# A change to a kernel

A Trainium2 kernel in Tile. Each change is traced through the code before it is run; then its result is given, and at the end why.

## The inputs

From the reference program:

~~~python
D_MODEL = 1024
BATCH = 1
SEQ = 128
DEPTH = 2
DEC_BATCH = 1
DEC_SEQ = 512
PAST_LEN = 128
GRID_W = 64
N_EVEN = (DEPTH + 1) // 2
N_ODD = DEPTH // 2
NA_HEADS = 8
NA_HEAD_DIM = 64
NA_WIDTH = NA_HEADS * NA_HEAD_DIM
NA_ROWS_MAX = 8
NA_COLS = 16
RPB_ROWS = 2 * NA_ROWS_MAX - 1
RPB_COLS = 2 * NA_COLS - 1
LRU_WIDTH = 512
LRU_BLOCKS = 8
LRU_BLOCK = LRU_WIDTH // LRU_BLOCKS
LRU_C = 8.0
CONV_WIDTH = 4
CONV_PAD_L = 2
CONV_PAD_R = 1
DIFF_HEADS = 8
DIFF_HEAD_DIM = 64
DIFF_WIDTH = DIFF_HEADS * 2 * DIFF_HEAD_DIM
EVEN_IN = 4 * NA_WIDTH + 2 * LRU_WIDTH
EVEN_OUT = NA_WIDTH + LRU_WIDTH
ODD_IN = 4 * DIFF_WIDTH
ROPE_BASE = 10000.0
Q_BLOCK = 128
EPS = 1e-6
NEG_INF = -1e30
kernel_name = 'hybrid_natten_rglru_diffattn_prefix_step'
~~~

The reference program's inputs, by name, type and shape:

~~~text
x_prompt: float32 [1, 128, 1024]
x_sample: float32 [1, 512, 1024]
c: float32 [1, 1024]
cache_na_k: float32 [1, 1, 128, 8, 64]
cache_na_v: float32 [1, 1, 128, 8, 64]
state_lru: float32 [1, 1, 2, 512]
cache_diff_k: float32 [1, 1, 128, 8, 128]
cache_diff_v: float32 [1, 1, 128, 8, 128]
c_ctx: float32 [1024]
e_norm: float32 [1, 1024]
e_ada_w: float32 [1, 1024, 3072]
e_ada_b: float32 [1, 3072]
e_w_in: float32 [1, 1024, 3072]
e_rpb: float32 [1, 8, 15, 31]
e_conv_w: float32 [1, 4, 512]
e_conv_b: float32 [1, 512]
e_lru_wa: float32 [1, 2, 8, 64, 64]
e_lru_ba: float32 [1, 2, 512]
e_lru_wx: float32 [1, 2, 8, 64, 64]
e_lru_bx: float32 [1, 2, 512]
e_lru_lam: float32 [1, 2, 512]
e_w_out: float32 [1, 1024, 1024]
o_norm: float32 [1, 1024]
o_ada_w: float32 [1, 1024, 3072]
o_ada_b: float32 [1, 3072]
o_w_in: float32 [1, 1024, 4096]
o_lq1: float32 [1, 64]
o_lk1: float32 [1, 64]
o_lq2: float32 [1, 64]
o_lk2: float32 [1, 64]
o_sub_g: float32 [1, 128]
o_w_out: float32 [1, 1024, 1024]
final_norm: float32 [1024]
~~~

## The kernel

This version passes the check below. Parts that the changes do not touch are left out, as marked.

~~~python
import heapq
import math
from contextlib import ExitStack
import numpy as np
import concourse.bass as bass
import concourse.tile as tile
from concourse import mybir
F32 = mybir.dt.float32
F32R = mybir.dt.float32r
BF16 = mybir.dt.bfloat16
AF = mybir.ActivationFunctionType
ALU = mybir.AluOpType
AX = mybir.AxisListType
PSUM = bass.MemoryType.PSUM
DRAM = bass.MemoryType.DRAM
D = 1024
KT = 8
LAT = 512
CTX = 128
TOK = LAT + CTX
HALF = TOK // 2
NB = LAT - HALF
XL = LAT + CTX + 4
CO = LAT + 4
EPS = 1e-6
NEG = -1e30
LAM_INIT = 0.8 - 0.6 * math.exp(-0.3)
KINDS = (0, 1, 1, 2)
KEYS = ((0, 64), (64, 128), (192, 128), (320, 64))
LAG_E1 = (2.13, 0.0)
LAG_E2 = (0.2, 3.75)
LAG_E3 = (3.85, 1.06)
LAG_O = (1.0, 0.98)
POOL = {"E3": ("dq",), "O": ("dq", "dk", "dg", "owv")}
LRU_ORD = "xb0 xb1 xb2 gb2 xb3 gb3 oa0 oa1"
E1_LAG = (0.61, 2.33)
E1_POS = ((5.6, 9.37, 5.86, 9.32), (5.6, 8.65, 5.53, 9.8), (5.6, 9.94, 5.43, 8.71), (5.6, 7.76, 5.87, 9.64))
NA_POS = ((0.57, 1.11, 2.07, 2.86, 3.64, 6.37, 7.05, 9.1, 8.8, 11.2, 11.3), (0.0, 1.2, 1.63, 2.96, 3.54, 6.2, 8.05, 9.79, 9.0, 11.2, 11.49))
NC_POS = (0.0, 2.65, 3.88, 7.23)
XB_LAG = 1.75
E2_LAG = (0.84, 0.95)
LRU_LAG = (2.22, 2.75, 4.76, 1.79)
LRU_POS = ((5.43, 7.09, 12.95, 1.17, 4.57, 11.4), (9.56, 15.86, 22.29, 1.05, 4.52, 10.27), (22.46, 30.62, 40.4, 0.89, 4.71, 6.55), (36.01, 41.87, 45.82, 1.42, 5.01, 9.55))
E3_POS = (13.96, 18.75, 24.98, 30.16, 35.55)
E3_LAG = (2.41, 0.67, 2.35, 1.34, 1.21, 1.04, 1.0)
NORM_LAG = (2.48, 4.7, 6.0, 1.67, 3.15, 0.81, 0.71)
OD_SCORE = (0.0, 1.88, 4.14, 6.01)
OD_COMB = (6.24, 10.33)
OD_TR = (14.63, 18.01, 21.14)
OD_PV = (19.6, 22.14, 24.1)
OD_END = (24.9, 5.33, 25.66)
OD_LAG = (4.35, 5.89, 6.5, 0.45)
OD_CTX = (3.82, 1.94, 1.4)
OD_LAST = (19.0, 25.0, 27.76, 25.29, 24.9)
# ... lines 55 to 60 stand in the diff
    V, S, G, PE, SP = nc.vector, nc.scalar, nc.gpsimd, nc.tensor, nc.sync
    A, B = slice(0, 64), slice(64, 128)
    ROWS = (A, B)
    def sbuf(stack, name, **kw):
        return stack.enter_context(tc.tile_pool(name=name, bufs=1, reuse_waits="tile", **kw))
    class Psum:
        def __init__(self, stack, name, **bufs):
            self.pools = {
                tag: stack.enter_context(tc.tile_pool(name=f"{name}_{tag}", bufs=n, space=PSUM, reuse_waits="tile"))
                for tag, n in bufs.items()
            }
        def __call__(self, tag, name, shape=(128, 512)):
            return self.pools[tag].tile(list(shape), F32, tag=tag, name=name)
    const = ctx.enter_context(tc.tile_pool(name="const", bufs=1))
    main = ctx.enter_context(tc.tile_pool(name="main", bufs=1))
    wp = ctx.enter_context(tc.tile_pool(name="wp", bufs=3))
    dram = ctx.enter_context(tc.tile_pool(name="dram", bufs=1, space=DRAM))
    spill = dram.tile([5, 128, D], F32, tag="spill", name="spill")
    spill2 = dram.tile([5, 128, D], F32, tag="spill2", name="spill2")
    def cload(name, shape, eng=G):
        t = const.tile(list(shape), F32, tag=name, name=name)
        eng.dma_start(t, I[name])
        return t
    def split(hi, lo, src, lag=0.0, eng=V, done=None):
        S.copy(hi, src)
        after(lag, lambda: (eng.tensor_tensor(lo, src, hi.bitcast(F32), ALU.subtract), done and done()))
# ... lines 87 to 100 stand in the diff
                self.loaded += 1
        def split(self, n, lag=0.0):
            while self.done <= min(n, len(self.todo) - 1) and self.done != self.hold:
                self.load(self.done)
                src, shape, name, pool, bufs = self.todo[self.done]
                pool = self.pools.get(pool, pool) if isinstance(pool, str) else pool
                if callable(pool):
                    hi, lo = pool()
# ... lines 109 to 114 stand in the diff
                    split(hi[:, c], lo[:, c], st[:, c], lag, eng, lambda n=self.done: put("w", n))
                self.ready[self.done] = (hi, lo)
                self.done += 1
                self.load(self.done + 1)
        def get(self, n):
            self.split(n)
            need(("w", n))
            return self.ready[n]
        def ahead(self, n):
            z = self.phase
            self.split(n + 1, globals()["LAG_" + z][0])
            after(globals()["LAG_" + z][1], lambda: self.split(n + 2, globals()["LAG_" + z][0]))
    W = Weights()
    clock = {"now": None, "side": [], "n": 0}
    def at(pos, fn):
        clock["n"] += 1
        heapq.heappush(clock["side"], (pos, clock["n"], fn))
    def after(lag, fn):
        if clock["now"] is None or not lag:
            fn()
        else:
            at(clock["now"] + lag, fn)
    def run(fill, side=()):
        clock["now"] = 0.0
        for pos, fn in side:
            at(pos, fn)
        q = clock["side"]
# ... lines 142 to 146 left out
        while q:
            clock["now"], _, fn = heapq.heappop(q)
# ... lines 149 to 155 left out
    def put(*key):
        emitted[key] = emitted.get(key, 0) + 1
    def need(*keys, n=1):
        for key in keys:
            assert emitted.get(key, 0) >= n, key
# ... lines 161 to 167 left out
    SP.dma_start(cvec, I["cvec"])
# ... lines 169 to 178 left out
    S.activation(th, cvec, AF.Tanh, scale=0.5)
    sc = const.tile([128, KT, 32], F32, tag="csilu", name="csilu")
    V.scalar_tensor_tensor(sc, th, 1.0, cvec, ALU.add, ALU.mult)
# ... lines 182 to 186 left out
    u0, u1, u2, u3, ch, cn = (const.tile([128, 8], F32, tag=f"u{n}", name=f"u{n}") for n in range(6))
    def lru_consts():
        ops = [
# ... lines 190 to 192 left out
            lambda: V.tensor_scalar(u3, lam, -1.0, 0.0, ALU.mult, ALU.max),
# ... lines 194 to 197 left out
            lambda: V.memset(u2, 1.0 / 19.0),
        ]
        for n in range(8, -1, -1):
            ops += [lambda: V.tensor_tensor(u2, u2, u1, ALU.mult), lambda n=n: V.tensor_scalar_add(u2, u2, 1.0 / (2 * n + 1))]
        return ops + [
# ... lines 203 to 209 stand in the diff
    oT = main.tile([128, KT, TOK], F32, tag="oT", name="oT")
    def rms(xt, pool, name):
        junk = pool.tile([128, D], BF16, tag="junk", name="junk" + name)
        ssq = pool.tile([128, 1], F32, tag="ssq", name="ssq" + name, bufs=4)
        S.activation(junk, xt, AF.Square, accum_out=ssq)
        v = pool.tile([128, 1], F32, tag="var", name="var" + name, bufs=4)
        V.tensor_scalar(v, ssq, 1.0 / D, EPS, ALU.mult, ALU.add)
        r = pool.tile([128, 1], F32, tag="rstd", name="rstd" + name, bufs=4)
        G.tensor_tensor(r, v, mhalf, ALU.pow)
        return r
    xsrc = [I["xs"][128 * t : 128 * t + 128, :] for t in range(4)] + [I["xp"]]
    Vhl = [vp.tile([128, 8, 128], F32R, tag=f"Vhl{t}", name=f"Vhl{t}") for t in range(5)]
    Vc = vp.tile([128, 512], F32, tag="Vc", name="Vc")
    wv_id = [W.add(I["e_wv"][q], [128, 2, 512], f"wv{q}") for q in range(4)]
    xn = []
    def ada_load(L, j, pool, bufs):
        sts = []
        for q in range(2):
            st = pool.tile([128, 4, 256], F32, tag="ast", name=f"ast{L}{j}{q}", bufs=bufs)
            SP.dma_start(st, I[f"{L}_ada_w"][j, q])
            sts.append(st)
        return sts
    def ada_mod(L, j, sts):
# ... lines 233 to 238 left out
        S.copy(msb, pa[:, 0:256])
        return msb
    def ada_fin(L, j, msb, pre=None):
# ... lines 242 to 249 left out
        V.tensor_scalar(M[:, j, 0:2], p2[:, 0:2], adab[L][:, 2 * j : 2 * j + 1], None, ALU.add)
        V.tensor_scalar(M[:, j, 2:4], p2[:, 2:4], adab[L][:, 2 * j + 1 : 2 * j + 2], normg[L][:, j : j + 1], ALU.add, ALU.mult)
        return p2
    ast = {0: ada_load("e", 0, zp, 6)}
    for t in range(5):
        xt = zp.tile([128, D], F32, tag=f"x{t}", name=f"x{t}")
        SP.dma_start(xt, xsrc[t])
# ... lines 257 to 271 left out
        for _ in range(n):
# ... lines 273 to 297 left out
    def e0_v(j, tiles):
        wh, wl = W.get(wv_id[j // 2])
# ... lines 300 to 314 left out
    for j in range(KT):
        if j % 2 == 0:
            W.load(j // 2 + 1)
# ... lines 318 to 323 left out
        if j % 2 == 1 and j + 1 < KT:
            W.split(j // 2 + 1)
# ... lines 326 to 333 left out
    def wcol(wname, idx, name):
        return W.add(I[wname][idx], [128, KT, 128], name)
# ... lines 336 to 339 left out
            wid[f"q{i + 1}"] = wcol("e_w", i + 1, f"q{i + 1}")
            wid[f"k{i + 1}"] = wcol("e_w", 5 + i, f"k{i + 1}")
    for i in range(2):
        wid[f"gb{i}"] = wcol("e_w", 16 + i, f"gb{i}")
    order_e2 = [(w[:2], int(w[2])) for w in LRU_ORD.split()]
# ... lines 345 to 354 stand in the diff
        src = vps[t].rearrange("p (h d) -> p h d", d=64)
        S.copy(Vhl[t][:, :, 0:64], src)
        V.tensor_tensor(Vhl[t][:, :, 64:128], src, Vhl[t][:, :, 0:64].bitcast(F32), ALU.subtract)
    S.copy(Vc, vps[4])
    SP.dma_start(O["na_v"], Vc)
    e0.close()
    e1 = ExitStack()
    ep = sbuf(e1, "e1")
    ps = Psum(e1, "e1", pj=3, s=2, t=2, o=1)
    def proj(n, name, evac):
        cur = {}
        def task(hb, kt):
            if kt == 0:
                cur["ps"] = ps("pj", f"{name}_{hb}")
            wh, wl = W.get(n)
            c = slice(HALF * hb, HALF * hb + HALF)
            mm3(cur["ps"][:, 0:HALF], wh[:, kt], wl[:, kt], hT_hi[:, kt, c], hT_lo[:, kt, c], kt == 0, kt == KT - 1)
            if hb == 0 and kt == 1:
                W.ahead(n)
# ... lines 374 to 376 left out
    def proj_raw(pool, n, name, scale, tag, done):
        st = {}
        def evac(hb, pp):
# ... lines 380 to 382 left out
            else:
# ... lines 384 to 386 left out
                done(st["raw"], st["cx"])
        return proj(n, name, evac)
    def proj_silu(pool, n, name, done, out=None, tag="sgt"):
        st = {"sg": out}
        def evac(hb, pp):
            if hb == 0 and out is None:
# ... lines 393 to 395 left out
            V.scalar_tensor_tensor(st["sg"][:, HALF * hb : HALF * hb + HALF], t, 1.0, pp[:, 0:HALF], ALU.add, ALU.mult)
            if hb == 1:
                done(st["sg"])
# ... lines 399 to 412 left out
        tiles = [pool.tile([128, 2, n], F32R, tag=f"{name}{b}", name=f"{name}{b}") for b in range(2)]
# ... lines 414 to 436 left out
        st = pool.tile(list(shape), F32, tag=tag, name=name + "_st")
# ... lines 438 to 450 left out
    def window(k, t):
        w0, step = KEYS[t]
# ... lines 453 to 462 left out
    def biases(h):
# ... lines 464 to 470 left out
        ):
            src = rb[:, :, jj + 8 : jj + 8 + n].rearrange("p r j -> p j r")
            dst = Tm[:, kind, 8 * d0 : 8 * (d0 + n)].rearrange("p (j r) -> p j r", r=8)
# ... lines 474 to 482 left out
    def na_head(i, a, pos):
        h = 2 * i + a
        rows = ROWS[a]
        st = {"P": [], "rs": [], "T": {}}
# ... lines 487 to 524 left out
        def pv(gi):
# ... lines 526 to 534 left out
            for g in order:
                ph, pl = st["T"].pop(g)
                if g == 1:
                    parts = ((4, ob[:], slice(0, 512)),)
                elif g == 0:
                    parts = ((0, ob[:, 0:256], slice(0, 256)), (1, ob[:, 128:384], slice(256, 512)))
                else:
                    parts = ((2, ob[:, 256:512], slice(0, 256)),
# ... lines 543 to 560 left out
    def na_ctx(i, pos):
        st = {}
        def c1():
            st["p"], st["rs"], rest = ctx_scores(ep, pair[i]["qc"], pair[i]["kc"], f"e{i}", [ps("s", f"cs{i}{a}")[:, 0:128] for a in range(2)])
            rest()
        def c2():
            store_k(ep, pair[i]["kc"], f"e{i}", O["na_k"][:, 128 * i : 128 * i + 128], ps("t", f"ktpe{i}")[:, 0:128])()
# ... lines 568 to 570 left out
        def c3():
# ... lines 572 to 574 left out
            st["pT"] = ep.tile([128, 256], F32, tag="cpT", name=f"cpT{i}")
            S.copy(st["pT"], tp[:, 0:256])
        def c4():
# ... lines 578 to 582 left out
            V.scalar_tensor_tensor(oT[:, i, LAT:TOK], po[:, 0:128], 0.5, pair[i]["sg"][:, LAT:TOK], ALU.mult, ALU.mult)
        return [(pos + p, f) for p, f in zip(NC_POS, (c1, c2, c3, c4))]
    def q_done(i):
        def f(r, cx):
            pair.setdefault(i, {})["Q"] = Q2 = ep.tile([128, 2, LAT], F32R, tag="Q", name=f"Q{i}", bufs=2)
            after(E1_LAG[0], lambda: (stack_q(Q2, r), put("q", i)))
            pair[i]["qc"] = cx
        return f
    def k_done(i):
        def f(r, cx):
            pair[i]["KH"] = KH = ep.tile([128, 2, LAT], F32R, tag="KH", name=f"KH{i}", bufs=2)
            pair[i]["KL"] = KL = KLs[i % 2]
            after(E1_LAG[1], lambda: (stack_k(KH, KL, r), put("k", i)))
            pair[i]["kc"] = cx
        return f
    def q_fill(i):
        return proj_raw(ep, wid[f"q{i}"], f"q{i}", 0.125, "rq", q_done(i))
    def k_fill(i):
        return proj_raw(ep, wid[f"k{i}"], f"k{i}", 1.0, "rk", k_done(i))
    ada_st = {}
    def ada_fill(j):
        def a():
            ada_st["m"] = ada_mod("o", j, ada_st.pop(j))
            if j + 1 < KT:
                ada_st[j + 1] = ada_load("o", j + 1, ep, 2)
# ... lines 608 to 617 stand in the diff
        g, f = f[16:], f[:16]
        for n in range(2):
            a0, a1 = ada_fill(2 * i + n)
            ja, jb = 4, 10
            jb = max(ja, jb)
            f += g[16 * n : 16 * n + ja] + a0 + g[16 * n + ja : 16 * n + jb] + a1 + g[16 * n + jb : 16 * n + 16]
        start = now + E1_POS[i][0]
# ... lines 625 to 630 stand in the diff
        fill += f
    run(fill, side)
    e1.close()
    ev.close()
    eg = ExitStack()
# ... lines 636 to 638 left out
    lp = sbuf(e2, "e2")
# ... lines 640 to 642 left out
    for n in range(2):
        XB = lp.tile([128, XL + 4], F32, tag=f"XB{n}", name=f"XB{n}")
        G.memset(XB, 0.0)
        XBs.append(XB)
    HX = XL // 2
# ... lines 648 to 659 stand in the diff
            n, c0 = (HALF, 0) if hb == 0 else (NB, HALF // 8)
            dst = XB[:, 2 : 2 + LAT].rearrange("p (r c) -> p c r", c=64)[:, c0 : c0 + n // 8, :]
            S.copy(dst, pp[:, 0:n].rearrange("p (c r) -> p c r", r=8))
            if hb:
                S.copy(XB[:, CO + 2 : CO + 2 + CTX], pp[:, NB:HALF])
                xc = lp.tile([128, XL], F32, tag="xc", name=f"xc{i}", bufs=3)
                S.activation(xc, XB[:, 0:XL], AF.Identity, bias=convw[:, i, 4:5], scale=convw[:, i, 0:1])
                for k in range(1, 4):
                    V.scalar_tensor_tensor(xc, XB[:, k : k + XL], convw[:, i, k : k + 1], xc, ALU.mult, ALU.add)
                xh = lp.tile([128, XL], F32R, tag="xh", name=f"xh{i}", bufs=2)
                xl = lp.tile([128, XL], F32R, tag="xl", name=f"xl{i}", bufs=2)
                after(XB_LAG, lambda: (split(xh[:], xl[:], xc[:]), put("xs", i)))
                lru_st[i] = {"xc": xc, "xh": xh, "xl": xl}
        return proj(wid[f"xb{i}"], f"xb{i}", evac)
    def lru_gate(i, g):
        st = lru_st[i]
        d, q = g // 2, g % 2
        if g == 0:
            st["thr"] = lp.tile([128, 2, XL], F32, tag="thr", name=f"thr{i}", bufs=2)
            st["thi"] = lp.tile([128, 2, XL], F32, tag="thi", name=f"thi{i}", bufs=2)
        need(("xs", i), ("lw", i))
        gh, gl = lw[i]
        pp = ps("g", f"g{i}{g}", (128, 2, 512))
        for hb in range(2):
            c = slice(HX * hb, HX * hb + HX)
            mm3(pp[:, hb, 0:HX], gh[:, g], gl[:, g], st["xh"][:, c], st["xl"][:, c], True, True)
        dst = st["thi"] if q else st["thr"]
        S.activation(dst[:, d].rearrange("p (a n) -> p a n", a=2), pp[:, :, 0:HX], AF.Tanh, scale=0.5,
                     bias=lb[:, 4 * i + g : 4 * i + g + 1])
    def lru_a(i):
# ... lines 690 to 712 stand in the diff
        aa, hs, u = st["aa"], st["thr"], st["thi"]
        L, C = slice(0, LAT), slice(CO, CO + CTX)
        V.tensor_tensor_scan(hs[:, 0, L], aa[:, 0, L], u[:, 0, L], st0[:, i : i + 1], ALU.mult, ALU.add)
        V.tensor_tensor_scan(hs[:, 0, C], aa[:, 0, C], u[:, 0, C], 0.0, ALU.mult, ALU.add)
        def rev(x, s):
# ... lines 718 to 729 stand in the diff
        V.scalar_tensor_tensor(o, hs[:, 0, CO : CO + CTX], 0.5, o, ALU.mult, ALU.mult)
    held = {}
    def out_fill(wids, kts, items, prep, tmp, xout, name, hooks, hold=None):
        st = {}
        last = len(kts) - 1
        def mm(k, n):
            t, half = items[k]
            if n == 0:
# ... lines 738 to 740 left out
                if hold is None or t >= HOLD:
                    st["ps"] = ps("pj", f"op{name}{half}{t}")
                else:
# ... lines 744 to 746 left out
                    elif t >= 2 and hold == 0:
                        held.setdefault(t, []).append(ps("pj", f"op{half}{t}"))
                    st["ps"] = held[t][half]
            first, final = hold != 1 or t >= HOLD, hold != 0 or t >= HOLD
            hi, lo, x, G_ = st[k]
            wh, wl = W.get(wids[half][n // 2])
            mm3(st["ps"], hi(kts[n]), lo(kts[n]), wh[:, n % 2], wl[:, n % 2], n == 0 and first, n == last and final)
            if n == 1 and k + 2 < len(items):
                st[k + 2] = prep(*items[k + 2])
            if (k, n) in hooks:
                hooks[k, n]()
            if n == last and final:
                tm = tmp(k)
                V.tensor_tensor(tm, st["ps"], gate[:, t // 4, 512 * half : 512 * half + 512], ALU.mult)
                G_.tensor_tensor(x, x, tm, ALU.add)
                xout(t, half, x)
        return [(0.65, lambda k=k, n=n: mm(k, n)) for k in range(len(items)) for n in range(last + 1)]
    def gate_fill(L, out, pool, tag, bufs, gbufs=1):
        st = {}
        def load(half):
            if half == 0:
                st["bb"] = pool.tile([128, D], F32, tag="gbias", name=f"gbias{L}")
                SP.dma_start(st["bb"], I[f"{L}_ada_bg"].partition_broadcast(128))
            st[half] = []
            for q in range(4):
                t = pool.tile([128, 2, 512], F32, tag=tag, name=f"astg{L}{half}{q}", bufs=bufs)
                SP.dma_start(t, I[f"{L}_ada_g"][half, q])
                st[half].append(t)
# ... lines 775 to 796 left out
        return lambda: load(0), [[(1.84, lambda: mm(0))], [(0.86, lambda: bc(0))], [(1.84, lambda: mm(1))], [(0.86, lambda: bc(1))]]
    selb, selb_cp = load_r(lp, "lws", "selb", [128, 2, 128])
    selb_cp()
    le0, ge = gate_fill("e", lambda: gate, lp, "ast", 5)
    le0()
    xa = []
    def prep_a(t, half):
        if not xa:
            xa.append([x2[:, n] for x2 in (lp.tile([128, 2, 512], F32, tag=tag, name="xae" + tag) for tag in ("xa", "gbias")) for n in range(2)])
            xa.extend([None] * 5)
        c = slice(128 * t, 128 * t + 128)
        if half == 0:
            xa[1 + t] = lp.tile([128, 2, 4, 128], F32R, tag="ast", name=f"ooa{t}", bufs=5)
            split(xa[1 + t][:, 0], xa[1 + t][:, 1], oT[:, 0:4, c])
# ... lines 811 to 814 left out
        SP.dma_start(x, xsrc[t][:, 512 * half : 512 * half + 512])
        return (lambda kt: oo[:, 0, kt]), (lambda kt: oo[:, 1, kt]), x, (V if (1, 0, 1, 0, 0, 1, 1, 0, 0, 0)[2 * t + half] else G)
    def tmp_a(k):
        return lp.tile([128, 512], F32, tag=("gsh", "gsl")[k % 2], name=f"optmpae{k}")
    def xout_ea(t, half, x):
        after(E2_LAG[1], lambda: SP.dma_start(spill2[t, :, 512 * half : 512 * half + 512], x))
    hooks = {}
    for h in range(2):
        hooks[5 * h, 2] = lambda h=h: W.split(woa[h][0] + 2, E2_LAG[0])
        hooks[5 * h + 4, 2] = lambda h=h: W.split(woa[h][1] + 2, E2_LAG[0])
    fa = out_fill(woa, (0, 1, 2, 3), [(t, h) for h in range(2) for t in (*range(HOLD, 5), *range(HOLD))], prep_a, tmp_a, xout_ea, "ea", hooks, 0)
    W.phase = "E2"
# ... lines 827 to 830 left out
    xb_end[0] = sum(c for c, _ in fill) + 0.1
    parts = ge[:]
    for kind, i in order_e2[1:]:
        if kind == "oa":
            fill += fa[20 * i : 20 * i + 20]
            continue
        f = xb_fill(i) if kind == "xb" else gb_fill(i)
        for n in (0, 1):
            if parts:
                z = (7, 14)[n]
                f = f[:z] + parts.pop(0) + f[z:]
        fill += f
# ... lines 843 to 850 stand in the diff
            side += [(g + b, lambda i=i: lru_b(i))]
    run(fill, side)
    SP.dma_start(O["lru"], fin)
    e2.close()
    def cache_v(pr):
        W.add(I["df_cv"][:, 256 * pr : 256 * pr + 256], [128, 256], f"cv{pr}", lambda: (vt[pr]["h"][4], vt[pr]["l"][4]))
# ... lines 857 to 862 left out
    vt = {}
    vq = ExitStack()
    vp0 = sbuf(vq, "vq")
    v_alloc(vp0, 0)
    e3 = ExitStack()
    op = sbuf(e3, "e3")
    M = MT["o"]
    W.pools["op"], W.hold = op, None
    wvo = {0: [W.add(I["o_wv"][0, q], [128, 4, 256], f"owv0{q}") for q in range(2)]}
    wid["q0"] = wcol("o_w", 0, "dq0")
    wid["k0"] = wcol("o_w", 8, "dk0")
    cache_v(0)
    e3st = {}
    def prep_b(t, half):
        c = slice(512 * half, 512 * half + 512)
        if half == 0:
# ... lines 879 to 881 left out
            SP.dma_start(xt, spill2[t] if t >= HOLD else xsrc[t])
            split(oh[:], ol[:], oT[:, 4:8, 128 * t : 128 * t + 128])
            e3st[t] = (xt, oh, ol)
        xt, oh, ol = e3st[t]
        return (lambda kt: oh[:, kt - 4]), (lambda kt: ol[:, kt - 4]), xt[:, c], G
    def tmp_b(k):
        return op.tile([128, 512], F32, tag="optmp", name=f"optmpe{k}", bufs=2)
    def xout_eb(t, half, x):
        if half:
            after(E3_LAG[0], lambda: e3_norm(t))
    def e3_norm(t):
        xt = e3st[t][0]
        SP.dma_start(spill[t], xt)
# ... lines 895 to 899 left out
        after(E3_LAG[1], scale)
    def e3_h(t):
# ... lines 902 to 906 left out
        for kt in range(KT):
            src = tp[:, kt // 4, 128 * (kt % 4) : 128 * (kt % 4) + 128]
            if kt < 4 or kt == 7:
                S.activation(hf[:, kt], src, AF.Identity, bias=M[:, kt, v : v + 1], scale=M[:, kt, 2 + v : 3 + v])
            else:
                V.tensor_scalar(hf[:, kt], src, M[:, kt, 2 + v : 3 + v], M[:, kt, v : v + 1], ALU.mult, ALU.add)
        sl = slice(128 * t, 128 * t + 128)
        split(hT_hi[:, :, sl], hT_lo[:, :, sl], hf[:], E3_LAG[2], done=lambda: put("h", t))
    def v_mm(pr, t, q):
        if q == 0:
            vt["ps"] = ps("pj", f"ov{pr}{t}")
        if t == 1 and q == 1:
            W.ahead(wvo[pr][1 if pr else 0])
        pp = vt["ps"][:, 0:256]
        sl = slice(128 * t, 128 * t + 128)
        need(("h", t))
        wh, wl = W.get(wvo[pr][q // 2])
        for kt in (2 * q, 2 * q + 1):
            mm3(pp, hT_hi[:, kt, sl], hT_lo[:, kt, sl], wh[:, kt % 4], wl[:, kt % 4], kt == 0, kt == KT - 1)
        if q == 3:
            d = vt[pr]
            if t < 4:
                split(d["h"][t][:], d["l"][t][:], pp)
            else:
                S.copy(d["c"], pp)
                SP.dma_start(O["df_v"][:, 256 * pr : 256 * pr + 256], d["c"])
    def v_fill(pr):
        return [(0.66, lambda t=t, q=q: v_mm(pr, t, q)) for t in ((4, 0, 1, 2, 3) if pr else range(5)) for q in range(4)]
    gate_o = []
    def new_gate():
        if not gate_o:
            gate_o.append(gp.tile([128, 2, D], F32, tag="gate", name="gate_o"))
        return gate_o[0]
    le0, go = gate_fill("o", new_gate, op, "ast", 4, 2)
    hooks = {(0, 0): lambda: W.split(wob[1][0], E3_LAG[3]), (0, 2): lambda: W.split(wob[1][1], E3_LAG[4]),
             (3, 1): lambda: W.split(wvo[0][0], E3_LAG[5]), (9, 3): lambda: W.split(wvo[0][1], E3_LAG[6])}
    items = [(0, 0), (1, 0), (0, 1), (1, 1)] + [(t, h) for t in (2, 3, 4) for h in range(2)]
    fill = out_fill(wob, (4, 5, 6, 7), items, prep_b, tmp_b, xout_eb, "eb", hooks, 1)
    side = [(E3_POS[t], lambda t=t: e3_h(t)) for t in range(5)]
    vf = v_fill(0)
    fill += vf
    for z, part in ((48, go[3]), (41, go[2]), (43, go[1]), (28, go[0]), (11, [(0.0, le0)])):
        fill[z:z] = part
    W.phase = "E3"
    run(fill, side)
# ... lines 952 to 958 left out
    SP.dma_start(ropes, I["rope"])
    subg = dp.tile([128, 1], F32, tag="subg", name="subg")
    G.dma_start(subg, I["sub_g"])
    lq = dp.tile([128, 4, 64], F32, tag="cp", name="lq")
    G.dma_start(lq, I["lq"])
# ... lines 964 to 967 left out
    def diff_consts():
        V.tensor_scalar(onesr, ident, 0.0, 1.0, ALU.mult, ALU.add)
        V.tensor_scalar_mul(subg, subg, 0.5 * (1.0 - LAM_INIT))
        V.tensor_tensor(ld, lq[:, 0:4:2], lq[:, 1:4:2], ALU.mult)
        V.tensor_reduce(le, ld, AX.X, ALU.add)
        S.activation(le, le, AF.Exp)
        V.tensor_tensor(nlam, le[:, 1:2], le[:, 0:1], ALU.subtract)
# ... lines 975 to 979 left out
    def rope(raw, name):
# ... lines 981 to 983 left out
        G.tensor_tensor(raw, raw, ropes[:, 0], ALU.mult)
        V.stream_shuffle(t3, t2, swap)
        G.tensor_tensor(raw, raw, t3, ALU.add)
# ... lines 987 to 1112 left out
    def split67(h, t):
        if not o67:
            o67.extend([vp0.tile([128, 2, 128], F32R, tag=f"V{x}{u}", name=f"o67{x}{u}") for x in "hl"] for u in range(5))
        hi, lo = o67[t]
# ... lines 1117 to 1142 left out
    def norm_tasks(h, pos):
        x = {}
        ts = range(5)
        def n1(qp):
# ... lines 1147 to 1165 left out
    def norm_last(part):
# ... lines 1167 to 1169 left out
        need(("end", 7, part), ("end", 7, 2))
        norm_a(7, ts, bp[:, 0], x)()
        def n2():
            norm_b(7, ts, x)
            after(NORM_LAG[3 + part], n3)
        def n3():
            bank = bp[:, 1, 0 : 128 * len(ts)]
            norm_c(bank, x, slice(0, 128 * len(ts)))
            for c, o in ((slice(256 * part, 256 * part + 256), 0), (slice(LAT, TOK), 256))[: 2 - part]:
                V.scalar_tensor_tensor(oT[:, 7, c], oT[:, 7, c], subg, bank[:, o : o + c.stop - c.start], ALU.mult, ALU.mult)
            put("dn", 7, part)
            for t in ts:
                split67(7, t)
        after(NORM_LAG[5 + part], n2)
    v_alloc(dp, 1)
    seq = [(c[0], int(c[1])) for c in "q0 k0 q1 k1 g0 v1 q2 k2 g1 q3 k3 g2 v2 q4 k4 g3 q5 k5 g4 v3 q6 k6 g5 q7 k7 g6 g7".split()]
    off = {"q": 0, "k": 8, "g": 16}
    for kind, n in seq:
        if kind == "v":
            wvo[n] = [W.add(I["o_wv"][n, q], [128, 4, 256], f"owv{n}{q}") for q in range(2)]
# ... lines 1190 to 1193 left out
    woa = [[W.add(I["o_wo"][half, q], [128, 2, 512], f"wooa{half}{q}", (lambda: tail) if half and not q else None)
# ... lines 1195 to 1198 left out
    wob = [[W.add(I["o_wo"][half, 3], [128, 2, 512], f"woob{half}", last_w if half else None)] for half in range(2)]
    xa = []
    def x_odd(t, half):
        return oT[:, t, 0:512] if half else xa[t]
    def prep_oa(t, half):
# ... lines 1204 to 1206 left out
        if half == 0:
            need(*(("dn", h) for h in range(6)))
            c = slice(128 * t, 128 * t + 128)
            split(hT_hi[:, 0:6, c], hT_lo[:, 0:6, c], oT[:, 0:6, c])
            if t == 4:
                xa.append(dp.tile([128, 512], F32, tag="xa4", name="xa4")[:])
        x = x_odd(t, half)
        SP.dma_start(x, spill[t, :, 512 * half : 512 * half + 512])
        return (lambda kt: hT_hi[:, kt, 128 * t : 128 * t + 128]), (lambda kt: hT_lo[:, kt, 128 * t : 128 * t + 128]), x, G
    def tmp_oa(k):
        return dp.tile([128, 512], F32, tag=("t2", "t3")[k % 2], name=f"optmpoa{k}")
    STEP = 13.0
    fill, mark = [], {}
    now = 0.0
    for kind, n in seq:
        if kind == "g":
            def done(sg, n=n):
                hd[n]["sg"] = sg
            f = proj_silu(dp, wid[f"g{n}"], f"dg{n}", done, tag="t2")
# ... lines 1226 to 1234 left out
        now += sum(c for c, _ in f)
        mark[kind, n] = now
    hooks = {(0, 2): lambda: W.split(woa[1][0]), (4, 2): lambda: W.split(woa[1][1]), (4, 4): lambda: W.split(woa[1][2]),
             divmod(43, 6): lambda: W.split(wob[0][0]), divmod(53, 6): lambda: W.split(wob[1][0])}
    fill += out_fill(woa, range(6), [(t, h) for h in range(2) for t in range(5)], prep_oa, tmp_oa, lambda t, half, x: None, "oa", hooks)
    total = sum(c for c, _ in fill)
    side = []
    T = []
    for h in range(8):
        T.append(max(mark["k", h] + OD_LAG[2], T[-1] + STEP + OD_DT[2 * h] if T else 0.0))
        T.append(T[-1] + STEP + OD_DT[2 * h + 1])
    T.append(T[-1] + STEP)
    for k in range(16):
        h, pp, p, q = k // 2, k % 2, T[k], T[k + 1]
        side += [(p + x, lambda h=h, t=2 * pp + n // 2, a=n % 2: score(h, t, a)) for n, x in enumerate(OD_SCORE)]
        side += [(p + x, lambda h=h, t=2 * pp + n: combine(h, t)) for n, x in enumerate(OD_COMB)]
        side += [(p + x, lambda h=h, pp=pp, g=g: trans(h, pp, g)) for g, x in enumerate(OD_TR)]
        side += [(p + x, lambda h=h, pp=pp, g=g: pv(h, pp, g)) for g, x in enumerate(OD_PV)]
        side += [(p + OD_END[0], lambda h=h, pp=pp: head_end(h, pp))]
        if pp:
            side += ctx_tasks(h, p + OD_END[1])
            if h < 7:
                side += norm_tasks(h, p + OD_END[2])
    ssqs = dp.tile([128, 5, 2], F32, tag="ssqs", name="ssqs")
    obs = {}
    def ob_mm(t, half, kt):
        need(("67", kt, t))
# ... lines 1262 to 1267 left out
        hi, lo = o67[t]
        wh, wl = W.get(wob[half][0])
        mm3(obs[t][half], hi[:, kt - 6], lo[:, kt - 6], wh[:, kt - 6], wl[:, kt - 6], kt == 6, kt == 7)
        if kt == 7 and half:
            ob_out(t)
    def ob_out(t):
        if "fn" not in obs:
            obs["fn"] = dp.tile([128, 2, 512], F32, tag="Q", name="fn", bufs=2)
            SP.dma_start(obs["fn"], I["final_norm"].rearrange("(a n) -> a n", a=2).partition_broadcast(128))
        for half in range(2):
# ... lines 1278 to 1280 left out
            (V if (0, 1, 0, 1, 1, 1, 0, 1, 0, 1)[2 * t + half] else G).tensor_tensor(x, x, tm, ALU.add)
            junk = dp.tile([128, 512], BF16, tag="cp", name=f"junkf{t}{half}")
            S.activation(junk, x, AF.Square, accum_out=ssqs[:, t, half : half + 1])
        after(Y_LAG[t], lambda: y_out(t))
    def y_out(t):
        v = dp.tile([128, 1], F32, tag="var", name=f"varf{t}", bufs=2)
        V.tensor_tensor(v, ssqs[:, t, 0:1], ssqs[:, t, 1:2], ALU.add)
        V.tensor_scalar(v, v, 1.0 / D, EPS, ALU.mult, ALU.add)
        r = dp.tile([128, 1], F32, tag="rstd", name=f"rstdf{t}", bufs=2)
        G.tensor_tensor(r, v, mhalf, ALU.pow)
        after(Y_LAG[5], lambda: y_store(t, r))
    def y_store(t, r):
        for half in range(2):
# ... lines 1294 to 1304 left out
    W.phase = "O"
# ... lines 1306 to 1310 left out
def _layout(inp):
# ... lines 1312 to 1352 left out
    T = np.zeros((8, 16, 8, 8, 48), np.float32)
# ... lines 1354 to 1385 left out
    for half, pos in ((0, rows), (1, cols)):
# ... lines 1387 to 1395 left out
def build(arrays):
    import concourse.bacc as bacc
    nc = bacc.Bacc("TRN2", target_bir_lowering=False, num_devices=1, dynamic_dma_scratch_size=8192)
    I = {k: nc.dram_tensor(f"in_{k}", a.shape, mybir.dt.from_np(a.dtype), kind="ExternalInput").ap() for k, a in arrays.items()}
# ... lines 1400 to 1420 left out
~~~

## The check

Each version is built for the chip and then run in the instruction-level simulator with its race detector on. The run must end, and the outputs must be finite and agree with the reference within bounds. A version can fail by a data race, a semaphore race, a deadlock, NaN or inf, wrong values, a read of memory that it has not written, or a refusal by the build. The simulator fills memory that was never written with NaN and refuses most reads of bytes that still belong to an earlier tile. Tile gives a tile its slot at its first write; tiles of one tag take their slots in the order in which the code first writes them, while other ready work may be reordered; a deadlock over slots is found when the kernel is built.

## Change 1, to the kernel above

~~~diff
--- before.py
+++ after.py
@@ -55,6 +55,10 @@
 Y_LAG = (1.24, 1.82, 0.66, 4.7, 2.87, 4.68)
 OD_DT = (0.47, 0.0, 0.06, 0.16, 0.0, 0.0, 0.0, 0.0, 0.0, 0.0, 0.0, -0.23, 0.28, -0.29, 0.0, 0.0)
 HOLD = 2
+EARLY_LAG = (4.0, 0.9, 2.5)
+EARLY_POS = ((2.0, 10.5, 15.0), (2.0, 10.5, 15.0), (2.0, 10.5, 15.0), (2.0,))
+EARLY_BUFS = 1
+LRU_POOL = ((0, 0, 1), (0, 0, 1), (0, 0, 1), (0, 0, 0))
 KORD = (0, 2, 4, 6, 1, 3, 5, 7)
 def body(ctx, tc, I, O):
     nc = tc.nc
@@ -87,14 +91,19 @@
     class Weights:
         def __init__(self):
             self.todo, self.staged, self.ready, self.loaded, self.done, self.hold = [], {}, {}, 0, 0, None
-            self.pools = {}
+            self.pools, self.parts = {}, {}
             self.phase = "E1"
         def add(self, src, shape, name, pool=None, bufs=None):
             self.todo.append((src, shape, name, pool or wp, bufs))
             return len(self.todo) - 1
+        def late(self, name, shape, pool=None, bufs=None):
+            return self.add(None, shape, name, pool, bufs)
         def load(self, n):
             while self.loaded <= min(n, len(self.todo) - 1, self.done + 1):
                 src, shape, name, _, _ = self.todo[self.loaded]
+                if src is None:
+                    self.loaded += 1
+                    continue
                 st = wp.tile(list(shape), F32, tag="wst", name=name + "_st", bufs=2)
                 SP.dma_start(st, src)
                 self.staged[self.loaded] = st
@@ -109,6 +118,15 @@
                 else:
                     hi = pool.tile(list(shape), F32R, tag="whi", name=name + "_hi", bufs=bufs)
                     lo = pool.tile(list(shape), F32R, tag="wlo", name=name + "_lo", bufs=bufs)
+                if src is None:
+                    need(("early", name))
+                    for dst, x in zip((hi, lo), self.parts[name]):
+                        SP.dma_start(dst[:].bitcast(F32), x)
+                    put("w", self.done)
+                    self.ready[self.done] = (hi, lo)
+                    self.done += 1
+                    self.load(self.done + 1)
+                    continue
                 st = self.staged.pop(self.done)
                 eng = G if name.rstrip("0123456789") in POOL.get(self.phase, ()) else V
                 for c in range(2) if self.done == 0 else (slice(None),):
@@ -203,7 +221,7 @@
             lambda: V.scalar_tensor_tensor(u2, u2, 2.0, u0, ALU.mult, ALU.mult),
             lambda: V.tensor_tensor(u3, u3, u2, ALU.add),
             lambda: V.tensor_scalar_mul(ch, u3, -4.0),
-            lambda: V.tensor_scalar_mul(cn, u3, 4.0),
+            lambda: V.tensor_scalar_mul(cn, u3, 2.0),
         ]
     hT_hi = main.tile([128, KT, TOK], F32R, tag="hT_hi", name="hT_hi")
     hT_lo = main.tile([128, KT, TOK], F32R, tag="hT_lo", name="hT_lo")
@@ -345,10 +363,10 @@
     woa = []
     for kind, i in order_e2:
         if kind == "oa":
-            woa.append([W.add(I["e_wo"][i, q], [128, 2, 512], f"woea{i}{q}") for q in range(2)])
+            woa.append([W.late(f"woea{i}{q}", [128, 2, 512]) for q in range(2)])
         else:
             wid[f"{kind}{i}"] = wcol("e_w", (12 if kind == "xb" else 16) + i, f"{kind}{i}")
-    wob = [[W.add(I["e_wo"][half, 2 + q], [128, 2, 512], f"woeb{half}{q}", *(("op", 2) if half else ())) for q in range(2)] for half in range(2)]
+    wob = [[W.late(f"woeb{half}{q}", [128, 2, 512], *(("op", 2) if half else ())) for q in range(2)] for half in range(2)]
     W.hold = wob[1][0]
     W.ahead(3)
     for t in range(4):
@@ -608,10 +626,29 @@
         return [(0.92, a)], [(0.25, lambda: ada_fin("o", j, ada_st["m"]))]
     def gb_fill(i):
         return proj_silu(ep if i < 2 else lp, wid[f"gb{i}"], f"gb{i}", lambda sg: None, oT[:, 4 + i])
+    early = [(I["lru_w"][2 * n : 2 * n + 2].rearrange("i p g n -> p i g n"), [128, 2, 4, 128], f"lw{n}") for n in range(2)]
+    early += [(I["e_wo"][i, 2 * x + q], [128, 2, 512], f"woe{'ab'[x]}{i}{q}") for x in range(2) for i in range(2) for q in range(2)]
+    ehi = oT[:, 6:8].rearrange("p a b -> p (a b)")[:, 0:1024].bitcast(F32R)
+    def early_split(n, p):
+        src, shape, name = early[n]
+        W.parts[name] = [dram.tile(shape, F32, tag=f"{name}_{x}", name=f"{name}_{x}") for x in "hl"]
+        flat = [p.rearrange("p a b c -> p (a b c)" if len(shape) == 4 else "p a b -> p (a b)") for p in W.parts[name]]
+        st = {}
+        def load():
+            st["w"] = ep.tile([128, 1024], F32, tag="est", name=f"est{n}", bufs=EARLY_BUFS)
+            SP.dma_start(st["w"], src if len(shape) == 4 else src.rearrange("p a b -> p (a b)"))
+        def low():
+            V.tensor_tensor(st["w"][:].bitcast(F32R), st["w"], ehi.bitcast(F32), ALU.subtract)
+        def store():
+            put("early", name)
+            SP.dma_start(flat[0], ehi.bitcast(F32))
+            SP.dma_start(flat[1], st["w"])
+        return [(p - EARLY_LAG[0], load), (p, lambda: S.copy(ehi, st["w"])), (p + EARLY_LAG[1], low), (p + EARLY_LAG[2], store)]
     fill = q_fill(0) + k_fill(0)
     side = [(6.0, caches), (7.0, lambda: ada_st.update({0: ada_load("o", 0, ep, 2)})), (8.0, lambda: biases(0))]
     side += [(1.0 + 0.8 * n, op) for n, op in enumerate(lru_consts())]
     now = sum(c for c, _ in fill)
+    n_early = 0
     for i in range(4):
         f = proj_silu(ep, wid[f"ga{i}"], f"ga{i}", lambda sg, i=i: pair[i].update(sg=sg))
         f += q_fill(i + 1) + k_fill(i + 1) if i < 3 else gb_fill(0) + gb_fill(1)
@@ -625,6 +662,9 @@
         side += [(start, lambda h=2 * i + 1: biases(h))]
         side += na_head(i, 0, start) + na_head(i, 1, start + E1_POS[i][1])
         side += na_ctx(i, start + E1_POS[i][2])
+        for p in EARLY_POS[i]:
+            side += early_split(n_early, start + p)
+            n_early += 1
         if i < 3:
             side += [(start + E1_POS[i][3], lambda h=2 * i + 2: biases(h))]
         now += sum(c for c, _ in f)
@@ -648,12 +688,13 @@
     lru_st = {}
     lw = {}
     def lru_w(i):
-        st = lp.tile([128, 4, 128], F32, tag="lws", name=f"lws{i}")
-        SP.dma_start(st, I["lru_w"][i])
+        need(("early", f"lw{i // 2}"))
         hi = lp.tile([128, 4, 128], F32R, tag="lwh", name=f"lwh{i}", bufs=2)
         lo = lp.tile([128, 4, 128], F32R, tag="lwl", name=f"lwl{i}", bufs=2)
         lw[i] = (hi, lo)
-        return lambda: (split(hi[:], lo[:], st[:]), put("lw", i))
+        for dst, x in zip((hi, lo), W.parts[f"lw{i // 2}"]):
+            SP.dma_start(dst[:].bitcast(F32), x[:, i % 2])
+        put("lw", i)
     def xb_fill(i):
         XB = XBs[i % 2]
         def evac(hb, pp):
@@ -690,23 +731,21 @@
         st = lru_st[i]
         thr, thi, xc = st["thr"], st["thi"], st["xc"]
         st["aa"] = aa = lp.tile([128, 2, XL], F32, tag="aa", name=f"aa{i}", bufs=2)
-        st["ss"] = ss = lp.tile([128, 2, XL], F32, tag="ss", name=f"ss{i}")
         for d in range(2):
             k = 4 * d + i
             S.activation(aa[:, d], thr[:, d], AF.Exp, bias=ch[:, k : k + 1], scale=ch[:, k : k + 1])
             S.activation(thr[:, d], thr[:, d], AF.Tanh, bias=cn[:, k : k + 1], scale=cn[:, k : k + 1])
             V.scalar_tensor_tensor(thi[:, d], thi[:, d], 1.0, xc, ALU.add, ALU.mult)
-        for d in range(2):
-            G.tensor_tensor(ss[:, d], aa[:, d], aa[:, d], ALU.mult)
-        after(LRU_LAG[0], lambda: (V.scalar_tensor_tensor(thr, ss, 1.0, thr, ALU.add, ALU.mult), put("la", i)))
+        put("la", i)
     def lru_b(i):
         for j in (i - 1, i):
             need(("la", j))
             S.activation(lru_st[j]["thr"], lru_st[j]["thr"], AF.Sqrt, scale=0.25)
         for j in (i - 1, i):
-            thr, thi = lru_st[j]["thr"], lru_st[j]["thi"]
+            thr, thi, aa = lru_st[j]["thr"], lru_st[j]["thi"], lru_st[j]["aa"]
+            V.scalar_tensor_tensor(thr, aa, 1.0, thr, ALU.add, ALU.mult)
             for d in range(2):
-                (V if ((1, 0), (0, 0), (1, 0), (0, 0))[j][d] else G).tensor_tensor(thi[:, d], thi[:, d], thr[:, d], ALU.mult)
+                (G if LRU_POOL[j][d] else V).tensor_tensor(thi[:, d], thi[:, d], thr[:, d], ALU.mult)
             after(LRU_LAG[1 + j - i + 1], lambda j=j: lru_c(j))
     def lru_c(i):
         st = lru_st[i]
@@ -718,12 +757,12 @@
             return x[:, 1, s][:, ::-1]
         V.tensor_tensor_scan(rev(hs, L), rev(aa, L), rev(u, L), st0[:, 4 + i : 5 + i], ALU.mult, ALU.add)
         V.tensor_tensor_scan(rev(hs, C), rev(aa, C), rev(u, C), 0.0, ALU.mult, ALU.add)
+        (G if LRU_POOL[i][2] else V).tensor_tensor(u[:, 0], hs[:, 0], hs[:, 1], ALU.add)
         G.tensor_copy(fin[:, i : i + 1], hs[:, 0, CO + CTX - 1 : CO + CTX])
         G.tensor_copy(fin[:, 4 + i : 5 + i], hs[:, 1, CO : CO + 1])
-        G.tensor_tensor(hs[:, 0], hs[:, 0], hs[:, 1], ALU.add)
         at(max(clock["now"] + LRU_LAG[3], gb_end[i]), lambda: lru_d(i))
     def lru_d(i):
-        hs = lru_st[i]["thr"]
+        hs = lru_st[i]["thi"]
         o = oT[:, 4 + i, 0:LAT].rearrange("p (c r) -> p r c", r=8)
         V.scalar_tensor_tensor(o, hs[:, 0, 0:LAT].rearrange("p (r c) -> p r c", c=64), 0.5, o, ALU.mult, ALU.mult)
         o = oT[:, 4 + i, LAT:TOK]
@@ -843,8 +882,8 @@
         (gb_end if kind == "gb" else xb_end)[i] = sum(c for c, _ in fill) + 0.1
     side = []
     for i in range(4):
-        w0, w1, g, n1, a, b = LRU_POS[i]
-        side += [(w0, lambda i=i: lw.update({("s", i): lru_w(i)})), (w1, lambda i=i: lw[("s", i)]())]
+        w0, _, g, n1, a, b = LRU_POS[i]
+        side += [(w0, lambda i=i: lru_w(i))]
         side += [(g + n1 * n, lambda i=i, n=n: lru_gate(i, n)) for n in range(4)]
         side += [(g + a, lambda i=i: lru_a(i))]
         if i % 2:
~~~

### Trace

1. Hunks in order.
- Constants: `EARLY_LAG`, `EARLY_POS`, `EARLY_BUFS`, `LRU_POOL`.
- `Weights`: `parts`, `late`, a skip in `load`, and in `split` a DMA branch into tags `whi`/`wlo`.
- `lru_consts`: `cn` is scaled by 2.0 instead of 4.0.
- `woa`/`wob` become late entries.
- `early_split`: tag `est` in `ep`, view `ehi` on `oT[:, 6:8]`, DRAM tiles `{name}_h`/`_l`.
- E1 schedule: the early tasks join `side`.
- `lru_w`: DMA straight into `lwh`/`lwl`; the `w1` task goes.
- `lru_a`/`lru_b`: tag `ss` and the Pool squares go; `(1+aa)` moves after the square root.
- `lru_c`/`lru_d`: the sum goes to `thi[:, 0]` and is read there.

2. Does the new gate formula give the same number? Let t be the tanh in `thr` and s = u3. `ch` = -4s, so a = exp(-4s(1+t)). Before, tanh(4s(1+t)) = (1-a²)/(1+a²); times (1+a²), then Sqrt with scale 0.25, gave 0.5·sqrt(1-a²). Now tanh(2s(1+t)) = (1-a)/(1+a). Sqrt with 0.25 gives 0.5·sqrt((1-a)/(1+a)), and `V.scalar_tensor_tensor(thr, aa, 1.0, thr, ALU.add, ALU.mult)` multiplies by (1+a). The result is 0.5·sqrt((1-a)(1+a)), the same. At t = -1 the argument is zero, not negative, so Sqrt stays finite. Values close.

3. Is `aa` still alive in `lru_b`? It has bufs=2. Pair (0,1) reaches `lru_b(1)` at 22.29 + 10.27 = 32.56, and `lru_c(1)` at 32.56 + 4.76 = 37.32. `aa2` is made at 40.4 + 4.71 = 45.11. Both slots have all their accesses emitted by then.

4. Does `thi` survive until `lru_d`? `lru_c(1)` at 37.32 plus 1.79 gives 39.11, while `thi2` is first requested at 40.4. `gb_end` may push this later; its initial values for 0 and 1 are left out. Before the change `thr` carried the same result, with the same bufs=2 and the same request time, and the other tile's slot is awaited by Tile.

5. Is the moved sum overwriting something still needed? `u[:, 0]` is input to the two forward scans, both emitted earlier; the reverse scans read `u[:, 1]`. The add reads `hs[:, 0]` and `hs[:, 1]`. Its four pad columns, 512 to 515, hold square-root values, so they are written. `fin` copies only read `hs`. For i = 0..2 the add is on Pool (`LRU_POOL[i][2]` = 1), for i = 3 on Vector. All operands are SBUF fp32, and Tile orders the engines.

6. Counts of the early work. `early` has 2 + 8 = 10 entries; `EARLY_POS` has 3+3+3+1 = 10. Entry 0 is `lw0`, entry 1 `lw1`, entry 2 `woea00`, entry 5 `woea11`, entry 6 `woeb00`, entry 9 `woeb11`. The source `I["e_wo"][i, 2 * x + q]` matches the removed `[i, q]` for oa and `[half, 2 + q]` for ob. The names asked for in `late` are the same strings.

7. Who else uses `ehi`? It covers 1024 of 1280 floats: all of `oT[:, 6]` and 384 columns of `oT[:, 7]`. In E1, `na_head`/`na_ctx` write rows 0..3 and `gb_fill(0)`, `gb_fill(1)` rows 4 and 5. Rows 6 and 7 are first filled by gb2 and gb3 in E2, after `run(fill, side)` emitted every store. Within the chain, trip 0 copies at 2.0 and stores at 4.5; trip 1 copies at 10.5 and stores at 13.0; trip 2 copies at 15.0. No copy is emitted before the preceding store inside one i. Across i, the store at 17.5 must precede the next start + 2.0. The length of one period depends on costs left out; the sum of two heads (8.65 plus about 11) suggests starts roughly that far apart. The next copy then falls later.

8. Can `est` with one slot deadlock? For trip 2, load is at 15.0 - 4.0 = 11.0, while trip 1's `low` is at 11.4 and its store at 13.0. So tile 2's first write is emitted before tile 1's last accesses, with bufs=1. The load must wait for tile 1's release, which needs that `low` and store. Do these depend on the load? `low` needs the copy at 10.5 and `ehi`; the store needs `low`. None reads tile 2. The store is behind the load in code order on SP, but the slot is given at first write and other ready work may be reordered past it, so the store goes out first and the load follows. No cycle through other tiles of the tag appears either, as tile 3's load comes after. What remains is a delay of the load, and copy 2 simply waits.

9. `load` and `split` by hand. gb3's `W.ahead` asks for the next two entries, `woea00` and `woea01`. `load` passes over `src is None` and raises `loaded`. `split` makes hi and lo, asserts `("early", "woea00")`, which E1 emitted, issues two DMAs, puts `("w", n)` and advances. `staged.pop` is not reached. In E1 the furthest look-ahead is gb1's, reaching xb0 and xb1, so no assertion fires early. `hold` is still `wob[1][0]`; woeb10 and woeb11 are taken in E3 from pool "op".

10. DMA types. The Trainium skill's DMA page says a float32r destination always casts and casts are SWDGE only. Here `dst[:].bitcast(F32)` and fp32 DRAM tiles make it plain, legal on SP. The bytes were rounded beforehand by `S.copy(ehi, ...)` and by `low` writing `.bitcast(F32R)` in place. Does a builder check demand that the matmul's float32r operand come from a rounding instruction? The Trainium skill does not say; it remains a risk.

11. The lw load: destination `[128, 1024]`, source `[128, 2, 4, 128]` from "i p g n -> p i g n". The element counts agree, 1024 per partition, in order i, g, n. The store goes to the flat view of `[128, 2, 4, 128]`, and `x[:, i % 2]` returns g, n for i. Shapes of unequal rank meet in one `dma_start`; whether the builder insists on equal ranks is not printed. The data order is right either way.

12. `lru_w` times: 5.43, 9.56, 22.46, 36.01. `lwh` has bufs=2: `lw2` at 22.46 follows the gates of i = 0 (12.95 to 16.46); `lw3` at 36.01 follows those of i = 1 (22.29 to 25.44). `put("lw", i)` precedes every gate. DRAM tiles are written wholly before these reads, and Tile tracks them as it does `spill`.

13. Space: `est` adds 4 KiB per partition in E1, `ss` leaves E2. The E1 total cannot be formed from the printed lines.

14. Weighing: arithmetic, names, ordering and slots close. The riskiest access is the `ehi` view over `oT[:, 6:8]`, closed by gb2/gb3 writing only in E2. What is left is refusal by the build, through the rank mismatch, the float32r producer or space, none shown by a printed line. The forecast is a pass, with refusal next.

Verdict before the run: it passes the check (chance of passing: 62 in 100).

### Result

The version deadlocked.

~~~text
DeadlockException: Deadlock detected!
Tile est2_1284 (needed by I-1285, InstDMACopy from kernel.py::639) is waiting for a slot of tag 'est' of pool 'e1' (bufs=1); all of that tag's slots are held by est1_1131.
Tile pt12_1413 (needed by I-1414, InstMatmult from kernel.py::538) is waiting for a slot of tag 't' of pool 'e1_t' (bufs=2); all of that tag's slots are held by pt10_1355, pt11_1390.
If the tiles on a line above must be live at the same time, raise bufs= for their tag or give some of them another tag.
  line 1446, in kernel: nc = build(arrays)
  line 1440, in build: with tile.TileContext(nc) as tc, ExitStack() as ctx:
~~~

## Trying a fix

The DMA I-1285 needs est2, but the one slot of tag `est` is held by est1. From `EARLY_LAG` and `EARLY_POS`, `early_split` emits load 2 at start + 15.0 - 4.0 = 11.0. Tile 1 is still due its `low` at 11.4 and its store at 13.0. Step 8 lets that store overtake the load; both are on SP, and the message shows that it did not. Likely the load heads SP's order, the store that must free est1 stands behind it, and the `S.copy(ehi, st["w"])` of est2 stalls Scalar and so the readers of pt10 and pt11, which leaves pt12 waiting. The change's 4.0 sets this off. A repair must emit each load after the preceding store. A shorter lead does so and, unlike a second slot, takes no space.

~~~diff
--- before.py
+++ after.py
@@ -56,5 +56,5 @@
 OD_DT = (0.47, 0.0, 0.06, 0.16, 0.0, 0.0, 0.0, 0.0, 0.0, 0.0, 0.0, -0.23, 0.28, -0.29, 0.0, 0.0)
 HOLD = 2
-EARLY_LAG = (4.0, 0.9, 2.5)
+EARLY_LAG = (1.5, 0.9, 2.5)
 EARLY_POS = ((2.0, 10.5, 15.0), (2.0, 10.5, 15.0), (2.0, 10.5, 15.0), (2.0,))
 EARLY_BUFS = 1
~~~

Loads now fall at 0.5, 9.0 and 13.5 after each start, stores at 4.5, 13.0 and 17.5, so every reuse of `est` within a trip of `i` follows the last access in code order. Across trips the next load comes later than 17.5 if starts lie about 20 apart, as the head positions suggest. No space is added. The pt12 wait should vanish with the est2 wait. A refusal over space or float32r, or a later fault, remains possible. Chance of passing: 75 in 100.

The patched version passed the check.

The run confirms that the `est` deadlock is gone; the patched version was not run on a chip. The patch cures the fault and gives up 2.5 units of lead for every `est` load. "A repair must emit each load after the preceding store" is too strong: with `EARLY_BUFS = 2`, only the store two tiles back would have to come first, for 4 KiB more. The wait of pt12, put on Scalar, and the starts "about 20 apart" rest partly on left-out lines.

## Why change 1 failed

The rule: where an engine keeps the written order, as here under `tc.manual_schedule()`, a load that waits for a slot must not stand on its queue ahead of the DMA that has to free that slot. The message names the waiting load and the held slot; that the store stands behind the load on SP is read from the code. The patch puts the load behind both `low` and the store, so the passing run does not show which of the two was stuck. Here the store `SP.dma_start(flat[1], st["w"])` is the tile's last use and shares SP with the load.

Before the change there was no tag `est`. The staged weights of tag `wst` are also loaded on SP, two slots deep, but `split` reads them last with a copy and a subtraction on compute engines. No SP store had to free such a slot, so even a lagged subtraction emitted after the next load was not behind it on SP.

On a chip. The build stops while the instructions are being ordered, so no program exists and nothing reaches a chip.

The trace in hindsight. Step 8 went wrong. It found the right place, then assumed that "the store goes out first and the load follows". The stated freedom to reorder does not hold under `tc.manual_schedule()`, which this kernel enters: there SP keeps the written order, and a store on SP does not pass a load on SP that waits for a slot. The step noted that the store is behind the load on SP, but set this aside and rested on the fact that neither `low` nor the store reads tile 2.

The printed lines show it: with one slot, a tile is live for 4.0 + 2.5 = 6.5, while entries 1 and 2 are 15.0 - 10.5 = 4.5 apart. In the patched version the life is 1.5 + 2.5 = 4.0, which fits. Step 8's "What remains is a delay of the load" and step 14's "ordering and slots close" fall with it.

The risks left in steps 10 and 11, the float32r operand and the unequal ranks, are not what stopped the build. The patched version alters neither place, and it passed the check.

To carry over. When a change adds a prefetch into a rotating tag, compare the time from a tile's load to its last use with the spacing of the loads times the number of slots. If a load is emitted before the last use that must free its slot, and both are on the same queue in the written order, do not count on that use overtaking it.
